# A change to a kernel

A Trainium2 kernel in raw Bass. Each change is traced through the code before it is run; then its result is given, and at the end why.

## The inputs

From the reference program:

~~~python
D_MODEL = 1024
BATCH = 1
SEQ = 512
DEPTH = 2
CHUNK = 64
Q_BLOCK = 128
A_WIDTH = D_MODEL // 2
A_HEADS = 4
A_DK = A_WIDTH // A_HEADS
A_DV = A_WIDTH // A_HEADS
B_WIDTH = D_MODEL - A_WIDTH
B_HEADS = 4
B_HEAD_DIM = B_WIDTH // (2 * B_HEADS)
EVEN_IN = 4 * A_WIDTH + 3 * B_WIDTH
C_HEADS = 16
C_HEAD_DIM = D_MODEL // C_HEADS
ODD_IN = 4 * D_MODEL + C_HEADS
D_FF = -(-8 * D_MODEL // (3 * 256)) * 256
N_EVEN = (DEPTH + 1) // 2
N_ODD = DEPTH // 2
ALPHA = (2 * DEPTH) ** 0.25
BETA = (8 * DEPTH) ** -0.25
MASK_VALUE = -1e30
kernel_name = "hybrid_hgrn2_diffattn_fox_deepnorm"
F32 = jnp.float32
_drawn_inputs = setup_inputs
def setup_inputs(seed: int = 0) -> dict:
    key = jax.random.key(seed)
    ks = jax.random.split(key, 21)
    nrm = lambda k, shape, s: jax.random.normal(k, shape, F32) * s
    d_in = D_MODEL ** -0.5
    return {
        "x": nrm(ks[0], (BATCH, SEQ, D_MODEL), 1.0),
        "even_w_in": nrm(ks[1], (N_EVEN, D_MODEL, EVEN_IN), d_in),
        "even_w_out": nrm(ks[2], (N_EVEN, D_MODEL, D_MODEL), d_in * BETA),
        "hgrn_lb_logits": nrm(ks[3], (N_EVEN, A_WIDTH), 0.1),
        "diff_lq1": nrm(ks[4], (N_EVEN, B_HEAD_DIM), 0.1),
        "diff_lk1": nrm(ks[5], (N_EVEN, B_HEAD_DIM), 0.1),
        "diff_lq2": nrm(ks[6], (N_EVEN, B_HEAD_DIM), 0.1),
        "diff_lk2": nrm(ks[7], (N_EVEN, B_HEAD_DIM), 0.1),
        "hgrn_norm_g": 1.0 + nrm(ks[8], (N_EVEN, A_DV), 0.02),
        "diff_norm_g": 1.0 + nrm(ks[9], (N_EVEN, 2 * B_HEAD_DIM), 0.02),
        "fox_w_in": nrm(ks[10], (N_ODD, D_MODEL, ODD_IN), d_in),
        "fox_w_out": nrm(ks[11], (N_ODD, D_MODEL, D_MODEL), d_in * BETA),
        "fox_b_f": 2.0 + nrm(ks[12], (N_ODD, C_HEADS), 0.1),
        "fox_qnorm_g": 1.0 + nrm(ks[13], (N_ODD, C_HEAD_DIM), 0.02),
        "fox_knorm_g": 1.0 + nrm(ks[14], (N_ODD, C_HEAD_DIM), 0.02),
        "ffn_w1": nrm(ks[15], (DEPTH, D_MODEL, 2 * D_FF), d_in),
        "ffn_w2": nrm(ks[16], (DEPTH, D_FF, D_MODEL), D_FF ** -0.5 * BETA),
        "ln1_g": 1.0 + nrm(ks[17], (DEPTH, D_MODEL), 0.02),
        "ln1_b": nrm(ks[18], (DEPTH, D_MODEL), 0.02),
        "ln2_g": 1.0 + nrm(ks[19], (DEPTH, D_MODEL), 0.02),
        "ln2_b": nrm(ks[20], (DEPTH, D_MODEL), 0.02),
    }
def setup_inputs(seed=0):
    import zlib
    import numpy as np
    out = dict(_drawn_inputs(seed))
    spreads = {}
    factors = {'diff_lq1': 3.054,
     'diff_lk1': 8.0,
     'diff_lq2': 8.0,
     'diff_lk2': 3.491,
     'hgrn_norm_g': 8.0,
     'diff_norm_g': 8.0,
     'fox_b_f': 64.0,
     'fox_qnorm_g': 8.0,
     'fox_knorm_g': 8.0}
    for name, (base, spread) in spreads.items():
        noise = np.random.default_rng([zlib.crc32(name.encode()), seed]).standard_normal(out[name].shape)
        drawn = base * np.exp(spread * noise) if base else spread * noise
        out[name] = __import__('jax').numpy.asarray(drawn.astype(out[name].dtype))
    for name, factor in factors.items():
        out[name] = (out[name] * factor).astype(out[name].dtype)
    return out
~~~

## The kernel

This version passes the check below. Parts that the changes do not touch are left out, as marked.

~~~python
import math
from contextlib import ExitStack
import concourse.bass as bass
from concourse import mybir
F32 = mybir.dt.float32
F32R = mybir.dt.float32r
BF16 = mybir.dt.bfloat16
U16 = mybir.dt.uint16
ALU = mybir.AluOpType
ACT = mybir.ActivationFunctionType
AX_X = mybir.AxisListType.X
P = 128
D = 1024
TS = 512
NT = TS // P
KD = D // P
DEPTH = 2
AH = 4
FH = 16
HD = 64
CHUNK = 64
D_FF = 2816
NF = D_FF // P
ALPHA = (2 * DEPTH) ** 0.25
LAM_INIT = 0.8 - 0.6 * math.exp(-0.3 * 0)
LEVELS = [64, 32, 16, 8, 4, 2, 1]
SLOT = 2048
RAW = 2
RING = 3
PIECES = 4
FOX_LEAD = [("q", 0), ("k", 0), ("v", 0)]
FOX_PARTS = [[("q", 1), ("k", 1), ("v", 2)], [("q", 2), ("k", 2), ("v", 3)], [("q", 3), ("k", 3), ("g", 0)],
             [("g", 1), ("g", 2), ("g", 3)]]
FOX_ORDER = FOX_LEAD + [x for part in FOX_PARTS for x in part]
PAIRS = FH // 2
PART_UNITS = 2 * NT
TINY = 2.0 ** -64
LN_EXP = "natural_log_exp_and_others"
def weight_chunks(w):
    out = []
    def feature_major(stage, m, n0):
        out.append((stage, [(0, m[:, n0:n0 + 256].rearrange("(k p) n -> p k n", p=P), KD, 256)], KD * 256))
    def token_major(stage, m, n0, k0, nk, width=512):
        src = m[k0 * P:(k0 + nk) * P, n0:n0 + width].rearrange("(k p) n -> p k n", p=P)
        out.append((stage, [(0, src, nk, width)], nk * width))
    def columns(stage, m, n0):
        token_major(stage, m, n0, 0, 4)
        token_major(stage, m, n0, 4, 4)
    def tail(l, mixer_out):
        for half in range(2):
            columns(f"out{l}", mixer_out, half * 512)
        for j in range(NF):
            w1 = w["ffn_w1"][l].rearrange("(k p) n -> p k n", p=P)
            out.append((f"up{l}", [(0, w1[:, :, j * P:(j + 1) * P], KD, P),
                                   (KD * P, w1[:, :, D_FF + j * P:D_FF + (j + 1) * P], KD, P)], SLOT))
        for half in range(2):
            k0 = 0
            for nk in ([2, 4, 4, 4, 4, 4], [4, 4, 4, 4, 4, 2])[half]:
                token_major(f"down{l}", w["ffn_w2"][l], half * 512, k0, nk)
                k0 += nk
# ... lines 61 to 88 left out
def build(nc, w, out):
# ... lines 90 to 93 left out
    with ExitStack() as ctx:
        top = [-(-nc.sbuf_base // 32) * 32]
        def at(name, shape, dt, offset):
            return nc.alloc_sbuf_tensor_at(name, shape, dt, offset=offset)
        def place(name, free, dt, size):
            t = at(name, [P, *free], dt, top[0])
            n = size
            for f in free:
                n *= f
            top[0] += -(-n // 32) * 32
            return t
# ... lines 105 to 107 left out
        x_res = place("x_res", [NT, D], F32, 4)
        xT_hi = place("xT_hi", [KD, TS], F32R, 4)
        xT_lo = place("xT_lo", [KD, TS], F32R, 4)
# ... lines 111 to 118 left out
        small = place("small", [48], F32, 4)
# ... lines 120 to 123 left out
        def take(name, free, dt, at_el):
            t = at(name, [P, *free], dt, arena + 4 * at_el)
            n = 1
            for f in free:
                n *= f
            return t, at_el + n
# ... lines 130 to 177 left out
        banks = ctx.enter_context(nc.psum_tensor("banks", [P, 8, 512], F32))
        psum = [banks[:, b, :] for b in range(8)]
        def sem(name):
            return ctx.enter_context(nc.semaphore(name))
        w_loaded = [sem(f"w_loaded{i}") for i in range(RAW)]
        hi_ready, lo_ready, w_used = sem("hi_ready"), sem("lo_ready"), sem("w_used")
        consts_in, out_done = sem("consts_in"), sem("out_done")
        rows_in = [sem(f"norm{l}_rows_in") for l in range(DEPTH)]
        x_in = [sem(f"x{t}_in") for t in range(NT)]
        lam_in, ident_in = sem("lam_in"), sem("ident_in")
        bank_full = [sem(f"bank{b}_full") for b in range(8)]
        freed = {"act": [sem(f"bank{b}_read_act") for b in range(8)],
                 "dve": [sem(f"bank{b}_read_dve") for b in range(8)]}
        act_step, dve_step = sem("act_step"), sem("dve_step")
        T_hi, T_lo = sem("T_hi"), sem("T_lo")
        S = {}
        def named(*names):
            for n in names:
                S[n] = sem(n)
        named("norm_done", "o_ready", "first_in", "first_hi", "first_lo", "oe_normed", "oe_z", "oe_hi", "oe_lo", "od_hi", "od_lo", "var_ready", "root_ready", "silu_done", "h_hi", "h_lo", "h_mul",
              "sig_done", "q_done", "gate_done", "i_done", "bq_done", "bk_done", "bv_done", "ln_arg",
              "ln_done", "decayed", "merge_done", "ms_done", "max_done",
              "exp_done", "mix_done", "pT_done", "lam_arg", "lam_exp", "f_arg", "f_ln", "logf_done",
# ... lines 201 to 203 left out
        PAIR = {(t, t): t for t in range(NT)} | {(0, 1): 4, (2, 3): 5, (0, 2): 6, (0, 3): 7, (1, 2): 8, (1, 3): 9}
        uses, bank_count, last = {}, [0] * 8, [None] * 8
# ... lines 206 to 222 left out
        N_CONSTS = len(consts)
        block = ctx.enter_context(nc.Block())
        def chunk_at(stage, i=0):
            return stage_chunks[stage][i]
        def hi(c, a, n):
            return w_hi[c % RING][:, a:a + n]
        def lo(c, a, n):
            return w_lo[c % RING][:, a:a + n]
        units = []
# ... lines 232 to 251 left out
        D_UNITS = AH * NT
        diff_pieces = [(c, p) for c in (stage_chunks["b_k"][1], *stage_chunks["a_g"]) for p in range(PIECES)]
        def pieces_at(s):
            return diff_pieces[s:s + 1]
        def gate_slot(h):
            return diff_pieces.index((stage_chunks["a_g"][h // 2], 2 * (h % 2) + 1))
        def gate_of(s, lag):
            for h in range(AH):
                if gate_slot(h) + lag == s:
                    return h
            return None
        def keys_at(s):
            for c, p in pieces_at(s) if s >= 0 else []:
                if chunks[c][0] == "b_k" and p % 2 == 1:
                    return groups_of(c)[p // 2]
            return None
        SPARE_BANK_UNIT = len(diff_pieces) - 3
        DIFF_ROUND = {1: stage_chunks["a_g"][1], 4: stage_chunks["out0"][0], 8: stage_chunks["out0"][1],
                      12: stage_chunks["out0"][2], D_UNITS + 2: stage_chunks["out0"][3]}
        def pieces_of(part):
            return [(c, p) for name, i in part for c in stage_chunks[f"fox{name}{i}"] for p in range(PIECES)]
        F_UNITS = PAIRS * NT
        fox_steps = [(piece, None) for piece in pieces_of(FOX_LEAD)]
        for j, part in enumerate(FOX_PARTS):
# ... lines 276 to 282 left out
        SCORE_BANKS = [(5, 6), (5, 7), (6, 7)]
        def heads_at(i):
            if not 0 <= i < len(fox_steps) or fox_steps[i][0] is None:
                return None
            c, p = fox_steps[i][0]
            stage = chunks[c][0]
            if stage[3] not in "qk":
                return None
            part, j = "qk".index(stage[3]), int(stage[4])
            return part, j, p, (2 * j + part) * NT + p
        def values_at(i):
            if not 0 <= i < len(fox_steps) or fox_steps[i][0] is None:
                return None
            c, p = fox_steps[i][0]
            stage = chunks[c][0]
            return (stage, p) if stage[3] == "v" and stage_chunks[stage][-1] == c else None
        def gate_at(i):
            if not 0 <= i < len(fox_steps) or fox_steps[i][0] is None:
                return None
            c, p = fox_steps[i][0]
            stage = chunks[c][0]
            return 2 * int(stage[4]) + p // 2 if stage[3] == "g" and p % 2 == 1 else None
        TURN_LAG = 4
# ... lines 306 to 326 left out
        def nth(kinds, u):
            return sum(1 for k, _, _ in units[:u] if k in kinds)
        MM = ("diag", "level", "near", "far")
        def unit_of(kind, h, n=0):
            return units.index((kind, h, n))
        def groups_of(c):
            stage = chunks[c][0]
            i = stage_chunks[stage].index(c)
            if stage.startswith("foxg"):
                return [(stage, 0), (stage, 1)]
            if stage in ("a_f", "a_q", "a_g", "b_q", "b_k"):
                return [(stage, 2 * i), (stage, 2 * i + 1)]
            if i % 2 == 1:
                return [(stage, t) for t in range(NT)]
            return []
        def targets(ap, b):
            return ap.rearrange("p t (n two b) -> p t n two b", two=2, b=b)[:, :, :, 1, :]
        def segments(h, z):
            if z == 1:
                return fT[:, h, :].rearrange("p (n two) -> p n two", two=2)
            at_el = TS - 2 * TS // z
            return spans[:, h % 2, at_el:at_el + TS // z].rearrange("p (n two) -> p n two", two=2)
        def span_of(h, t):
            at_el = TS - 2 * TS // P + t
            return spans[:, h % 2, at_el:at_el + 1]
        def halves(ap, b):
            return ap.rearrange("p (n two b) -> p n two b", two=2, b=b)
        def silu_buf(j):
            return silu_g[:, j, :]
        def h_buf(j):
            return psum[4 + j % 2]
        @block.tensor
        def _(pe):
            mm = nc.tensor.matmul
            def open_bank(key, bank, reader):
                if last[bank]:
                    who, count = last[bank]
                    pe.wait_ge(freed[who][bank], count)
                read_count[reader][bank] += 1
                bank_count[bank] += 1
                last[bank] = (reader, read_count[reader][bank])
                uses[key] = (bank, bank_count[bank], reader)
                return psum[bank]
            def close_bank(key, ins):
                ins.then_inc(bank_full[uses[key][0]], 1)
            def used_with_bank(c, key):
                chunk_used[c] = (bank_full[uses[key][0]], uses[key][1])
            alone = [0]
            def used_alone(c, ins):
                ins.then_inc(w_used, 1)
                alone[0] += 1
                chunk_used[c] = (w_used, alone[0])
            gid = [0]
            gemm_banks = [4]
            def next_gemm_bank():
                gid[0] += 1
                return (gid[0] - 1) % gemm_banks[0]
            def products(acc, l_hi, l_lo, r_hi, r_lo, first, final):
                mm(acc, l_hi, r_lo, start=first, stop=False)
                mm(acc, l_lo, r_hi, start=False, stop=False)
                return mm(acc, l_hi, r_hi, start=False, stop=final)
            def weights_in(c):
                pe.wait_ge(hi_ready, c + 1)
                pe.wait_ge(lo_ready, c + 1)
            def feature_chunk(c, reader):
                stage, _, _ = chunks[c]
                weights_in(c)
                for j, key in enumerate(groups_of(c)):
                    acc = open_bank(key, next_gemm_bank(), reader)
                    for k in range(KD):
                        a = k * 256 + j * P
                        ins = products(acc[:, :], hi(c, a, P), lo(c, a, P), xT_hi[:, k, :], xT_lo[:, k, :],
                                       k == 0, k == KD - 1)
                        if k == KD // 2 - 1:
                            yield
                    close_bank(key, ins)
                    if j == 1:
                        used_with_bank(c, key)
                    yield
            def token_chunk(c, reader, src_hi, src_lo, k_base, first, final, width=512, places=None):
                stage, _, size = chunks[c]
                nk = size // width
# ... lines 409 to 429 left out
            acc_bank = [None] * NT
            def columns(stage, reader, src_hi=xT_hi, src_lo=xT_lo, places=None):
                a, b = stage_chunks[stage]
                yield from token_chunk(a, reader, src_hi, src_lo, 0, True, False, places=places)
                yield from token_chunk(b, reader, src_hi, src_lo, 4, False, True)
            def drain(pieces):
                for _ in pieces:
                    pass
            def turn_tile(tag, t, src, ready, first_bank, rounds=(0, 1)):
                for r in rounds:
                    if r == rounds[0]:
                        ready()
                    key = (tag, t, r)
                    at_bank = first_bank[r] if isinstance(first_bank, tuple) else first_bank + r - rounds[0]
                    acc = open_bank(key, at_bank, "dve")
                    for j in range(4):
                        f = (4 * r + j) * P
                        ins = nc.tensor.transpose(acc[:, j * P:(j + 1) * P], src[:, t, f:f + P], ident[:, :])
                    close_bank(key, ins)
            def wait_tiles(n):
                pe.wait_ge(T_hi, 2 * n)
                pe.wait_ge(T_lo, 2 * n)
            pe.wait_ge(ident_in, 16)
            for t in range(NT):
                turn_tile("x", t, x_res, lambda: pe.wait_ge(x_in[t], 16), 2 * t)
            turned_tiles = [NT]
            def turn_normed(tag, step, t, bank):
                turn_tile(tag, t, x_res, lambda: pe.wait_ge(S["norm_done"], step * NT + t + 1), bank)
            def even_out():
                a, b, c2, d2 = stage_chunks["out0"]
                rest = token_chunk(b, "dve", xT_hi, xT_lo, 4, False, ("out0", 0))
                begun = {}
                accs = (6, 7, 3, 0)
                def turn(t):
                    turn_tile("o0", t, o_even, lambda: pe.wait_ge(S["o_ready"], t + 1), 2, (1,))
                def begin(t):
                    open_bank(("out0", 1, "acc", t), accs[t], "dve")
                    begun[t] = uses[("out0", 1, "acc", t)]
                    weights_in(c2)
                    tok = slice(t * P, (t + 1) * P)
                    for k in range(4):
                        ins = products(psum[accs[t]][:, :], o_hi_e[:, k, tok], o_lo_e[:, k, tok],
                                       hi(c2, k * 512, 512), lo(c2, k * 512, 512), k == 0, False)
                    if t == NT - 1:
                        used_alone(c2, ins)
                def first(t):
                    pe.wait_ge(S["od_hi"], t + 1)
                    pe.wait_ge(S["od_lo"], t + 1)
                    next(rest)
                src = [(c2, o_hi_e, o_lo_e, 0), (d2, xT_hi, xT_lo, 4)]
                def second(t):
                    acc_bank[t] = begun[t]
                    tail_tile(("out0", 1), t, src, (1,))
                def turn_norm(t, banks):
                    turn_normed("n1_0", 0, t, banks)
# ... lines 485 to 509 left out
            def out_tiles(l, first, src, turn_banks):
                parts = range(len(src))
                def second(t):
                    open_bank((f"out{l}", 1, "acc", t), (2, 3, 0, 1)[t], "dve")
                    acc_bank[t] = uses[(f"out{l}", 1, "acc", t)]
                    tail_tile((f"out{l}", 1), t, src, parts, True)
                def turn(t):
                    turn_normed(f"n1_{l}", 2 * l, t, turn_banks[t])
                first(0)
                first(1)
                second(0)
                second(1)
                first(2)
                turn(0)
                first(3)
                turn(1)
                second(2)
                second(3)
                gemm_banks[0], gid[0] = 4, 2
                turn(2)
                up_product(l, 0, 0)
                turn(3)
                up_product(l, 1, 0)
                turned_tiles[0] += NT
            def fox_out():
                a, b, c2, d2 = stage_chunks["out1"]
                drain(first_out[1])
                rest = token_chunk(b, "dve", xT_hi, xT_lo, 4, False, ("out1", 0))
                def first(t):
                    pe.wait_ge(S["o_hi"], PAIRS - 1 + t + 1)
                    pe.wait_ge(S["o_lo"], PAIRS - 1 + t + 1)
                    next(rest)
                out_tiles(1, first, [(c2, o_hi4, o_lo4, 0), (d2, xT_hi, xT_lo, 4)], ((4, 5), (2, 3), (6, 7), (4, 5)))
            def tail_tile(name, t, parts, which, start=False):
                key = (*name, t)
                acc = psum[acc_bank[t][0]][:, :]
                tok = slice(t * P, (t + 1) * P)
                for n in which:
                    c, src_hi, src_lo, k0 = parts[n]
                    if t == 0:
                        weights_in(c)
                    nk = chunks[c][2] // 512
                    for k in range(nk):
                        ins = products(acc, src_hi[:, k0 + k, tok], src_lo[:, k0 + k, tok],
                                       hi(c, k * 512, 512), lo(c, k * 512, 512),
                                       start and n == 0 and k == 0, n == len(parts) - 1 and k == nk - 1)
                    if n == len(parts) - 1:
                        uses[key] = acc_bank[t]
                        close_bank(key, ins)
                        if t == NT - 1:
                            used_with_bank(c, key)
                    elif t == NT - 1:
                        used_alone(c, ins)
            def down_tiles(l, parts):
                tile = lambda t, which: tail_tile((f"down{l}", 1), t, parts, which)
                if l == 1:
                    for t in range(NT):
                        tile(t, range(3))
                    return
                def turn(t):
                    turn_normed("n2_0", 1, t, 4 + 2 * (t % 2))
# ... lines 571 to 602 left out
            def swiglu(l):
# ... lines 604 to 621 left out
                for i in range(6):
                    pe.wait_ge(S["h_lo"], l * NF + k0 + chunks[cs[i]][2] // 512)
                    drain(token_chunk(cs[i], "dve", hT_hi, hT_lo, k0, i == 0, (f"down{l}", 0) if i == 5 else False))
                    k0 += chunks[cs[i]][2] // 512
# ... lines 626 to 635 left out
            def fox_start(i):
# ... lines 637 to 647 left out
                for half in range(2):
                    if half == 1:
                        wait_tiles(turned_tiles[0] + NT)
                    tok = slice(half * (TS // 2), (half + 1) * (TS // 2))
                    for k in range(KD):
                        ins = products(acc[0:FH, tok], hi(c, k * FH, FH), lo(c, k * FH, FH), xT_hi[:, k, tok],
                                       xT_lo[:, k, tok], k == 0, k == KD - 1)
                close_bank("fox_f", ins)
                used_with_bank(c, "fox_f")
            def opening_chunk(c):
                for part in range(2):
                    tok = slice(part * (TS // 2), (part + 1) * (TS // 2))
                    for j, key in enumerate(groups_of(c)):
                        if part == 0:
                            open_bank(key, next_gemm_bank(), "act")
                        acc = psum[uses[key][0]][:, tok]
                        for k in range(KD):
                            if j == 0 and k % 4 == 0:
                                pe.wait_ge(T_hi, 4 * part + 3 + k // 4)
                                pe.wait_ge(T_lo, 4 * part + 3 + k // 4)
                            if part == 0 and j == 0 and k in (0, 2, 4):
                                pe.wait_ge(S["first_lo"], k // 2 + 1)
                            if part == 0 and j == 0 and k == 6:
                                weights_in(c)
                            a = k * 256 + j * P
                            ins = products(acc, hi(c, a, P), lo(c, a, P), xT_hi[:, k, tok], xT_lo[:, k, tok],
                                           k == 0, k == KD - 1)
                        if part == 1:
                            close_bank(key, ins)
                            if j == 1:
                                used_with_bank(c, key)
            opening_chunk(stage_chunks["a_f"][0])
            for c in stage_chunks["a_f"][1:] + stage_chunks["a_q"]:
                drain(feature_chunk(c, "act"))
            def unit_products(u):
                kind, h, n = units[u]
                if kind in MM:
                    acc = open_bank(("unit", u), 4 + nth((*MM, "value"), u) % 4, "dve")
                    pe.wait_ge(S["decayed"], nth(MM, u) + 1)
                k, q = kT[:, h, :], qT[:, h, :]
# ... lines 688 to 731 left out
            N = D_UNITS
# ... lines 733 to 736 left out
            def turn_gated(h):
                pe.wait_ge(S["oe_normed"], NT)
                acc = open_bank(("oe", h), uses[("a_g", h)][0], "dve")
                for t in range(NT):
                    ins = nc.tensor.transpose(acc[:, t * P:(t + 1) * P], o_even[:, t, h * P:(h + 1) * P], ident[:, :])
                close_bank(("oe", h), ins)
            def diff_values(u):
                h, i = u // NT, u % NT
                if u == 0:
                    pe.wait_ge(S["bv_done"], NT)
                pe.wait_ge(S["pT_done"], u + 1)
                acc = open_bank(("diff", u), uses[("a_g", 2)][0] if u == SPARE_BANK_UNIT else 3, "dve")
                for j in range(i + 1):
                    ins = mm(acc[:, 0:P], pT_diff[:, u % 2, j * P:(j + 1) * P], bv[:, j, h * P:(h + 1) * P],
                             start=j == 0, stop=j == i)
                close_bank(("diff", u), ins)
# ... lines 753 to 789 left out
            def turn_heads(part, j, t, n):
                pe.wait_ge(S["qn_done"], n + 1)
                key = ("heads", n)
                acc = open_bank(key, 3, "act")
                for i in range(2):
                    ins = nc.tensor.transpose(acc[:, i * P:(i + 1) * P], qn[:, n % 3, i * P:(i + 1) * P], ident[:, :])
                close_bank(key, ins)
# ... lines 797 to 817 left out
            def turn_pair(u):
                pe.wait_ge(S["fnorm"], u + 1)
                for m in range(2):
                    acc = open_bank(("fT", u, m), 3 + m, ("act", "dve")[m])
                    for j in range(u % NT + 1):
                        ins = nc.tensor.transpose(acc[:, j * P:(j + 1) * P], p_fox[:, u % 3, m, j * P:(j + 1) * P],
                                                  ident[:, :])
                    close_bank(("fT", u, m), ins)
# ... lines 826 to 877 left out
        def _(sp):
            def load(c, which=slice(None)):
                if c >= RAW:
                    sp.wait_ge(lo_ready, c - RAW + 1)
                for off, src, a, b in chunks[c][1][which]:
                    dst = w_raw[c % RAW][:, off:off + a * b].rearrange("p (a b) -> p a b", a=a)
                    first = c == 0 and off == 0
                    sp.dma_start(dst, src).then_inc(S["first_in"] if first else w_loaded[c % RAW], 16)
            sp.dma_start(ident[:, :], w["c_ident"]).then_inc(ident_in, 16)
            x = w["x"][0].rearrange("(t p) d -> p t d", p=P)
            for t in range(NT):
                if t < 2:
                    load(0, slice(t, t + 1))
                sp.dma_start(x_res[:, t, :], x[:, t, :]).then_inc(x_in[t], 16)
            load(1)
            for dst, src in consts:
                sp.dma_start(dst, src).then_inc(consts_in, 16)
            for dst, src in lam_loads:
                sp.dma_start(dst, src).then_inc(lam_in, 16)
            def ffn_rows(l):
                sp.wait_ge(*chunk_used[stage_chunks[f"down{l}"][6]])
                for i, name in enumerate(("ln2_g", "ln2_b")):
                    sp.dma_start(rows_ffn[:, i, :], w[name][l:l + 1, :].to_broadcast([P, D])).then_inc(rows_in[l], 16)
            for c in range(2, len(chunks)):
                if c == stage_chunks["down0"][-1] + 1:
                    ffn_rows(0)
                for l in range(DEPTH):
                    if c == chunk_at(("out0", "up1")[l]):
                        if l == 0:
                            sp.wait_ge(S["act_free"], 1)
                            sp.wait_ge(S["ms_done"], AH)
                        else:
                            sp.wait_ge(S["fexp"], F_UNITS)
                        for i, name in enumerate(("ln1_g", "ln1_b")):
                            sp.dma_start(norm_rows[2 * l][:, i, :], w[name][l:l + 1, :].to_broadcast([P, D])
                                         ).then_inc(rows_in[l], 16)
                if c == chunk_at("foxk1"):
                    sp.wait_ge(S["c_split"], 1)
                    for k in range(3):
                        sp.dma_start(c_rows[k * FH:(k + 1) * FH, :], c_parts[0:FH, k, :]).then_inc(S["c_in"], 16)
                load(c)
            ffn_rows(1)
            o = out[0].rearrange("(t p) d -> p t d", p=P)
            for t in range(NT - 1):
                sp.wait_ge(S["norm_done"], 3 * NT + t + 1)
                sp.dma_start(o[:, t, :], x_res[:, t, :]).then_inc(out_done, 16)
            sp.wait_ge(S["norm_done"], 4 * NT)
            sp.dma_start(o[:, NT - 1, 0:D // 2], x_res[:, NT - 1, 0:D // 2]).then_inc(out_done, 16)
            sp.wait_ge(out_done, 16 * (NT + 1))
        @block.gpsimd
        def _(pool):
            for c, (_, _, size) in enumerate(chunks):
# ... lines 930 to 933 left out
                for a in range(0, size, 512):
# ... lines 935 to 944 left out
                    if c == 0 and a + n < size:
                        ins.then_inc(S["first_lo"], 1)
                ins.then_inc(lo_ready, 1)
        def reader_of(eng, counts):
            def full(key):
                bank, n, _ = uses[key]
                eng.wait_ge(bank_full[bank], n)
                return psum[bank]
            def chain(ins, s):
                ins.then_inc(s, 1)
                counts[id(s)] = counts.get(id(s), 0) + 1
                eng.wait_ge(s, counts[id(s)])
            return full, chain
        @block.scalar
        def _(act):
# ... lines 960 to 970 left out
            def hi_upto(n):
                while rounded[0] < min(n, len(chunks)):
                    c = rounded[0]
                    act.wait_ge(w_loaded[c % RAW], need[c])
                    if c >= RING:
                        act.wait_ge(*chunk_used[c - RING])
                    size = chunks[c][2]
                    chain(fn(w_hi[c % RING][:, 0:size], w_raw[c % RAW][:, 0:size], ACT.Copy), hi_ready)
                    rounded[0] += 1
            def split_hi(tag, t, rounds=(0, 1)):
                for r in rounds:
                    acc = full((tag, t, r))
                    dst = xT_hi[:, 4 * r:4 * r + 4, t * P:(t + 1) * P]
                    src = acc[:, :].rearrange("p (k n) -> p k n", k=4)
                    if tag == "o0":
                        chain(fn(dst, src, ACT.Copy, scale=gains[:, 1:2]), S["od_hi"])
                    else:
                        chain(fn(dst, src, ACT.Copy), T_hi)
            def root(dst, src, arg_sem, n, done, scale=1.0, bias=0.0):
                act.wait_ge(arg_sem, n)
                step(fn(dst, src, ACT.Ln, scale=scale, bias=bias))
                chain(fn(dst, dst, ACT.Exp, scale=-0.5), done)
            def evac(key, dst, src_fn, func=ACT.Copy, scale=1.0):
                acc = full(key)
                release(fn(dst, src_fn(acc), func, scale=scale), key)
            whole = lambda acc: acc[:, :]
            half = SLOT // 2
            act.wait_ge(S["first_in"], 16)
            chain(fn(w_hi[0][:, 0:half], w_raw[0][:, 0:half], ACT.Copy), S["first_hi"])
            split_hi("x", 0)
            act.wait_ge(w_loaded[0], 16)
            chain(fn(w_hi[0][:, half:SLOT], w_raw[0][:, half:SLOT], ACT.Copy), hi_ready)
            rounded[0] = 1
            for t in range(1, NT):
                split_hi("x", t)
            hi_upto(3)
            act.wait_ge(S["lam_arg"], 1)
            chain(fn(small[:, 0:2], small[:, 0:2], ACT.Exp), S["lam_exp"])
            chain(fn(small[:, 16:20], small[:, 16:20], ACT.Exp), S["lam_exp"])
            def projected(stage, dst, func):
                for h in range(AH):
                    hi_upto(stage_chunks[stage][h // 2] + 3)
                    evac((stage, h), dst[:, h, :], whole, func)
            projected("a_f", kT, ACT.Sigmoid)
# ... lines 1015 to 1018 left out
            def unit_act(u):
                kind, h, n = units[u]
                if kind == "value":
                    acc = full(("value", h))
                    release(fn(o_even[:, :, h * P:(h + 1) * P], acc[:, :].rearrange("p (t n) -> p t n", t=NT),
                               ACT.Copy), ("value", h))
                    for t in range(NT):
                        chain(fn(junk[:, :], o_even[:, t, h * P:(h + 1) * P], ACT.Square,
                                 accum_out=stats[:, t, h:h + 1]), S["ms_done"] if t == NT - 1 else act_step)
# ... lines 1028 to 1048 left out
            N = D_UNITS
# ... lines 1050 to 1135 left out
            def ln_root(step_n, t):
                root(stats[:, t, 14:15], stats[:, t, 13:14], S["ln_arg"], step_n * NT + t + 1, S["ln_done"],
                     bias=eps_ln[:, 0:1])
# ... lines 1139 to 1167 left out
            swiglu_act(0)
            def out_hi(f, tok=slice(0, TS), n=0):
                act.wait_ge(S["o_gated"], f + n + 1)
                dst = o_hi4[:, f, tok] if f < 4 else xT_hi[:, f, tok]
                chain(fn(dst, oT[:, f, tok], ACT.Copy, scale=0.5), S["o_hi"])
            def prob_copy(u):
                n = (u % NT + 1) * P
                acc = full(("fT", u, 0))
                if u >= 2:
                    full(("fv", u - 2))
                release(fn(pT_fox[:, u % 2, 0, 0:n], acc[:, 0:n], ACT.Copy), ("fT", u, 0))
                act.sem_inc(S["fpT_a"], 1)
            def turned_heads(part, j, t, n):
                acc = full(("heads", n))
                dst = qk[:, j % 2, part, :, t * P:(t + 1) * P]
                src = acc[:, 0:256].rearrange("p (k n) -> p k n", k=2)
                release(fn(dst, src, ACT.Copy, scale=gains[:, 4 + part:5 + part]), ("heads", n))
                act.sem_inc(S["qk_done"], 1)
# ... lines 1186 to 1262 left out
            act.wait_ge(S["norm_done"], 4 * NT + 1)
            nc.scalar.dma_start(o[:, NT - 1, D // 2:D], x_res[:, NT - 1, D // 2:D]).then_inc(out_done, 16)
        @block.vector
        def _(dve):
# ... lines 1267 to 1272 left out
            split = [0]
            def split_lo(tag, t, rounds=(0, 1)):
                for r in rounds:
                    split[0] += 1
                    acc = full((tag, t, r))
                    dve.wait_ge(T_hi, split[0])
                    tok = slice(t * P, (t + 1) * P)
                    dst = xT_lo[:, 4 * r:4 * r + 4, tok]
                    high = xT_hi[:, 4 * r:4 * r + 4, tok].bitcast(F32)
                    src = acc[:, :].rearrange("p (k n) -> p k n", k=4)
                    release(tt(dst, src, high, ALU.subtract), (tag, t, r))
                    dve.sem_inc(T_lo, 1)
            def split_mixed(t):
                acc = full(("o0", t, 1))
                dve.wait_ge(S["od_hi"], t + 1)
                tok = slice(t * P, (t + 1) * P)
                ins = stt(xT_lo[:, 4:8, tok], acc[:, :].rearrange("p (k n) -> p k n", k=4), gains[:, 1:2],
                          xT_hi[:, 4:8, tok].bitcast(F32), ALU.mult, ALU.subtract)
                release(ins, ("o0", t, 1))
                dve.sem_inc(S["od_lo"], 1)
            def refine(r, var, tmp):
                step(tt(tmp, r, r, ALU.mult))
                step(tt(tmp, tmp, var, ALU.mult))
                step(ts(tmp, tmp, -0.5, 1.5, ALU.mult, ALU.add))
                step(tt(r, r, tmp, ALU.mult))
            for t in range(NT):
                split_lo("x", t)
            dve.wait_ge(ident_in, 16)
            dve.wait_ge(consts_in, 16 * N_CONSTS)
            dve.wait_ge(lam_in, 16 * len(lam_loads))
            step(v.tensor_copy(ident_bf[:, :], ident[:, :]))
            step(v.memset(eps_ln[:, 0:1], 1e-5))
            step(v.memset(eps_ln[:, 1:2], 1e-6))
            step(v.tensor_copy(fox_mask[:, :], masks_f32[:, 0, :]))
            step(v.tensor_copy(diff_mask[:, :], masks_f32[:, 1, :]))
            step(v.tensor_copy(level_mask[:, :, :], masks_f32[:, 2:n_masks, :]))
# ... lines 1309 to 1334 left out
            def multiplied(kind, h, n=0):
                bank, cnt, _ = uses[("unit", unit_of(kind, h, n))]
                dve.wait_ge(bank_full[bank], cnt)
            def widen(h, z):
                seg = segments(h, z)
                nb = TS // (2 * z)
                q, k = halves(qT[:, h, :], z)[:, :, 1, :], halves(kT[:, h, :], z)[:, :, 0, :]
                tt(q, q, seg[:, :, 0:1].to_broadcast([P, nb, z]), ALU.mult)
                tt(k, k, seg[:, :, 1:2].to_broadcast([P, nb, z]), ALU.mult)
                wide = segments(h, 2 * z).rearrange("p n two -> p (n two)")
                chain(tt(wide, seg[:, :, 0], seg[:, :, 1], ALU.mult), S["decayed"])
# ... lines 1346 to 1388 left out
            def head_roots(n):
                total, r, tmp = stats[:, :, 0:4], stats[:, :, 8:12], stats[:, :, 16:20]
                dve.wait_ge(S["root_ready"], n)
                step(stt(tmp, r, -0.5 / P, r, ALU.mult, ALU.mult))
                step(stt(tmp, total, P * 1e-6, tmp, ALU.add, ALU.mult))
                step(stt(r, tmp, 1.5, r, ALU.add, ALU.mult))
            def norm_heads(t, part, done):
                o = o_even[:, t, 512 * part:512 * (part + 1)].rearrange("p (h d) -> p h d", h=AH)
                chain(tt(o, o, stats[:, t, 8:12].unsqueeze(2).to_broadcast([P, AH, P]), ALU.mult), done)
            U = len(units)
# ... lines 1399 to 1404 left out
            N = D_UNITS
            for s in range(N + 4):
# ... lines 1407 to 1447 left out
                if h is not None:
                    y = a_gate[:, h, :]
                    release(stt(y, full(("oe", h))[:, :], gains[:, 0:1], y, ALU.mult, ALU.mult), ("oe", h))
                    dve.sem_inc(S["oe_z"], 1)
            head_roots(2)
            for t in range(3):
                norm_heads(t, 1, S["o_ready"])
            def add_left(key, t, half):
                xs = x_res[:, t, half * 512:(half + 1) * 512]
                release(stt(xs, xs, ALPHA, full(key)[:, :], ALU.mult, ALU.add), key)
                step(v.bn_stats(stats[:, t, 6 * half:6 * half + 6], xs))
            def norm_tile(tag, name, n, t):
                add_left((*name, 1, t), t, 1)
                st = stats[:, t, :]
                chain(v.bn_aggr(st[:, 12:14], st[:, 0:12]), S["ln_arg"])
                dve.wait_ge(rows_in[n // 2], 32 * (n % 2 + 1))
                gain, bias = (norm_rows[n][:, i, :] for i in range(2))
                xs = x_res[:, t, :]
                step(stt(xs, xs, st[:, 12:13], gain, ALU.subtract, ALU.mult))
                dve.wait_ge(S["ln_done"], n * NT + t + 1)
                r, tmp = st[:, 14:15], st[:, 15:16]
                step(stt(tmp, st[:, 13:14], 1e-5, r, ALU.add, ALU.mult))
                step(stt(tmp, tmp, -0.5, r, ALU.mult, ALU.mult))
                step(stt(r, tmp, 1.5, r, ALU.add, ALU.mult))
                if tag == "n2_1" and t == NT - 1:
                    for cols in (slice(0, D // 2), slice(D // 2, D)):
                        chain(stt(xs[:, cols], xs[:, cols], r, bias[:, cols], ALU.mult, ALU.add), S["norm_done"])
                    return
                chain(stt(xs, xs, r, bias, ALU.mult, ALU.add), S["norm_done"])
# ... lines 1477 to 1512 left out
            def swiglu_dve(l):
                for j in range(NF):
                    dve.wait_ge(S["silu_done"], l * NF + j + 1)
                    if j >= 2:
                        dve.wait_ge(S["h_hi"], l * NF + j - 1)
                    acc = full((f"up{l}", j, 1))
                    release(tt(h_buf(j), silu_buf(j), acc[:, :], ALU.mult), (f"up{l}", j, 1))
                    dve.sem_inc(S["h_mul"], 1)
                    if j >= 1:
                        lo_h(l, j - 1)
                lo_h(l, NF - 1)
                for t in range(NT):
                    add_left((f"down{l}", 0, t), t, 0)
                for t in range(NT):
                    norm_tile(f"n2_{l}", (f"down{l}",), 2 * l + 1, t)
                    if l == 0 and t >= 1:
                        split_lo("n2_0", t - 1)
                if l == 0:
                    split_lo("n2_0", NT - 1)
            def lo_h(l, j):
                dve.wait_ge(S["h_hi"], l * NF + j + 1)
                chain(tt(hT_lo[:, j, :], h_buf(j), hT_hi[:, j, :].bitcast(F32), ALU.subtract), S["h_lo"])
            mixer_tail(0)
            swiglu_dve(0)
            def square_sums(part, j, t, n):
                dve.wait_ge(S["sq_done"], n + 1)
                m = fox_ms[:, n % 2, :, :]
                chain(v.tensor_reduce(m[:, 0, :], sq[:, n % 2, :].rearrange("p (h d) -> p h d", h=4), AX_X, ALU.add),
                      S["qsum"])
            def fox_heads(part, j, t, n):
                m = fox_ms[:, n % 2, :, :]
                dve.wait_ge(S["qroot"], n + 1)
                total, r, tmp = m[:, 0, :], m[:, 1, :], m[:, 2, :]
                step(stt(tmp, r, -0.5 / HD, r, ALU.mult, ALU.mult))
                step(stt(tmp, total, HD * 1e-6, tmp, ALU.add, ALU.mult))
                step(stt(r, tmp, 1.5, r, ALU.add, ALU.mult))
                if n >= 3:
                    full(("heads", n - 3))
                chain(tt(qn[:, n % 3, :].rearrange("p (h d) -> p h d", h=4),
                         q_raw[:, n % 2, :].rearrange("p (h d) -> p h d", h=4),
                         m[:, 1, :].unsqueeze(2).to_broadcast([P, 4, HD]), ALU.mult), S["qn_done"])
            def out_gate(f, src, tok=slice(0, TS)):
                dve.wait_ge(S["g_done"], f + 1)
                return stt(oT[:, f, tok], gT[:, f % 2, tok], 1.0, src, ALU.add, ALU.mult)
            def out_lo(f, tok=slice(0, TS), n=0):
                dve.wait_ge(S["o_hi"], f + n + 1)
                high = o_hi4[:, f, tok] if f < 4 else xT_hi[:, f, tok]
                dst = o_lo4[:, f, tok] if f < 4 else xT_lo[:, f, tok]
                chain(stt(dst, oT[:, f, tok], 0.5, high.bitcast(F32), ALU.mult, ALU.subtract), S["o_lo"])
# ... lines 1562 to 1639 left out
_INS = ["x", "even_w_in", "even_w_out", "hgrn_lb_logits", "diff_lq1", "diff_lk1", "diff_lq2", "diff_lk2",
# ... lines 1641 to 1664 left out
def kernel(**inputs):
# ... lines 1666 to 1671 left out
    for name, a in [(n, inputs[n]) for n in _INS] + list(_constants().items()):
        a = _np.ascontiguousarray(a)
        arrays[f"in_{name}_dram"] = a
        args[name] = nc.dram_tensor(f"in_{name}_dram", a.shape, _mybir.dt.from_np(a.dtype),
                                    kind="ExternalInput").ap()
    out = nc.dram_tensor("out_0_dram", (1, TS, D), F32, kind="ExternalOutput").ap()
# ... lines 1678 to 1681 left out
~~~

## The check

Each version is built for the chip and then run in the instruction-level simulator with its race detector on. The run must end, and the outputs must be finite and agree with the reference within bounds. A version can fail by a data race, a semaphore race, a deadlock, NaN or inf, wrong values, a read of memory that it has not written, or a refusal by the build. The simulator fills memory that was never written with NaN and refuses most reads of bytes that still belong to an earlier tile.

## Change 1, to the kernel above

~~~diff
--- before.py
+++ after.py
@@ -184,6 +184,7 @@
         consts_in, out_done = sem("consts_in"), sem("out_done")
         rows_in = [sem(f"norm{l}_rows_in") for l in range(DEPTH)]
         x_in = [sem(f"x{t}_in") for t in range(NT)]
+        x_right = [sem(f"x{t}_right_in") for t in range(2)]
         lam_in, ident_in = sem("lam_in"), sem("ident_in")
         bank_full = [sem(f"bank{b}_full") for b in range(8)]
         freed = {"act": [sem(f"bank{b}_read_act") for b in range(8)],
@@ -450,8 +451,12 @@
                 pe.wait_ge(T_hi, 2 * n)
                 pe.wait_ge(T_lo, 2 * n)
             pe.wait_ge(ident_in, 16)
-            for t in range(NT):
-                turn_tile("x", t, x_res, lambda: pe.wait_ge(x_in[t], 16), 2 * t)
+            x_banks = ((4, 6), (5, 7), (2, 3), (4, 5))
+            def turn_x(t, rounds=(0, 1)):
+                landed = x_right[t] if rounds == (1,) else x_in[t]
+                turn_tile("x", t, x_res, lambda: pe.wait_ge(landed, 16), x_banks[t], rounds)
+            turn_x(0, (0,))
+            turn_x(1, (0,))
             turned_tiles = [NT]
             def turn_normed(tag, step, t, bank):
                 turn_tile(tag, t, x_res, lambda: pe.wait_ge(S["norm_done"], step * NT + t + 1), bank)
@@ -542,6 +547,8 @@
                 out_tiles(1, first, [(c2, o_hi4, o_lo4, 0), (d2, xT_hi, xT_lo, 4)], ((4, 5), (2, 3), (6, 7), (4, 5)))
             def tail_tile(name, t, parts, which, start=False):
                 key = (*name, t)
+                apart = name == ("down1", 1) and t == NT - 1
+                closing = len(parts) - (2 if apart else 1)
                 acc = psum[acc_bank[t][0]][:, :]
                 tok = slice(t * P, (t + 1) * P)
                 for n in which:
@@ -549,11 +556,21 @@
                     if t == 0:
                         weights_in(c)
                     nk = chunks[c][2] // 512
+                    if n > closing:
+                        for q in range(2):
+                            right = open_bank(("last", q), 6 + q, "dve")
+                            for k in range(nk):
+                                a = k * 512 + 256 * q
+                                ins = products(right[:, 0:256], src_hi[:, k0 + k, tok], src_lo[:, k0 + k, tok],
+                                               hi(c, a, 256), lo(c, a, 256), k == 0, k == nk - 1)
+                            close_bank(("last", q), ins)
+                        used_with_bank(c, ("last", 1))
+                        continue
                     for k in range(nk):
                         ins = products(acc, src_hi[:, k0 + k, tok], src_lo[:, k0 + k, tok],
                                        hi(c, k * 512, 512), lo(c, k * 512, 512),
-                                       start and n == 0 and k == 0, n == len(parts) - 1 and k == nk - 1)
-                    if n == len(parts) - 1:
+                                       start and n == 0 and k == 0, n == closing and k == nk - 1)
+                    if n == closing:
                         uses[key] = acc_bank[t]
                         close_bank(key, ins)
                         if t == NT - 1:
@@ -655,27 +672,42 @@
                 close_bank("fox_f", ins)
                 used_with_bank(c, "fox_f")
             def opening_chunk(c):
-                for part in range(2):
+                keys = groups_of(c)
+                for key in keys:
+                    open_bank(key, next_gemm_bank(), "act")
+                def quarter(j, part, k0, nk=KD // 2):
                     tok = slice(part * (TS // 2), (part + 1) * (TS // 2))
-                    for j, key in enumerate(groups_of(c)):
-                        if part == 0:
-                            open_bank(key, next_gemm_bank(), "act")
-                        acc = psum[uses[key][0]][:, tok]
-                        for k in range(KD):
-                            if j == 0 and k % 4 == 0:
-                                pe.wait_ge(T_hi, 4 * part + 3 + k // 4)
-                                pe.wait_ge(T_lo, 4 * part + 3 + k // 4)
-                            if part == 0 and j == 0 and k in (0, 2, 4):
-                                pe.wait_ge(S["first_lo"], k // 2 + 1)
-                            if part == 0 and j == 0 and k == 6:
-                                weights_in(c)
-                            a = k * 256 + j * P
-                            ins = products(acc, hi(c, a, P), lo(c, a, P), xT_hi[:, k, tok], xT_lo[:, k, tok],
-                                           k == 0, k == KD - 1)
-                        if part == 1:
-                            close_bank(key, ins)
-                            if j == 1:
-                                used_with_bank(c, key)
+                    acc = psum[uses[keys[j]][0]][:, tok]
+                    for k in range(k0, k0 + nk):
+                        if part == 0 and j == 0 and k in (0, 2, 4):
+                            pe.wait_ge(S["first_lo"], k // 2 + 1)
+                        if part == 0 and j == 0 and k == 6:
+                            weights_in(c)
+                        a = k * 256 + j * P
+                        ins = products(acc, hi(c, a, P), lo(c, a, P), xT_hi[:, k, tok], xT_lo[:, k, tok],
+                                       k == 0, k == KD - 1)
+                    return ins
+                def split_parts(n):
+                    pe.wait_ge(T_hi, n)
+                    pe.wait_ge(T_lo, n)
+                split_parts(2)
+                quarter(0, 0, 0)
+                turn_x(0, (1,))
+                turn_x(1, (1,))
+                quarter(1, 0, 0)
+                split_parts(4)
+                quarter(0, 0, 4)
+                turn_x(2)
+                turn_x(3)
+                quarter(1, 0, 4)
+                for j, key in enumerate(keys):
+                    if j == 0:
+                        split_parts(7)
+                    quarter(j, 1, 0)
+                    if j == 0:
+                        split_parts(8)
+                    close_bank(key, quarter(j, 1, 4))
+                used_with_bank(c, keys[1])
             opening_chunk(stage_chunks["a_f"][0])
             for c in stage_chunks["a_f"][1:] + stage_chunks["a_q"]:
                 drain(feature_chunk(c, "act"))
@@ -885,9 +917,12 @@
                     sp.dma_start(dst, src).then_inc(S["first_in"] if first else w_loaded[c % RAW], 16)
             sp.dma_start(ident[:, :], w["c_ident"]).then_inc(ident_in, 16)
             x = w["x"][0].rearrange("(t p) d -> p t d", p=P)
-            for t in range(NT):
-                if t < 2:
-                    load(0, slice(t, t + 1))
+            load(0, slice(0, 1))
+            for cols in (slice(0, D // 2), slice(D // 2, D)):
+                for t in range(2):
+                    sp.dma_start(x_res[:, t, cols], x[:, t, cols]).then_inc(x_in[t] if cols.start == 0 else x_right[t], 16)
+            load(0, slice(1, 2))
+            for t in range(2, NT):
                 sp.dma_start(x_res[:, t, :], x[:, t, :]).then_inc(x_in[t], 16)
             load(1)
             for dst, src in consts:
@@ -997,12 +1032,15 @@
             half = SLOT // 2
             act.wait_ge(S["first_in"], 16)
             chain(fn(w_hi[0][:, 0:half], w_raw[0][:, 0:half], ACT.Copy), S["first_hi"])
-            split_hi("x", 0)
+            split_hi("x", 0, (0,))
+            split_hi("x", 1, (0,))
             act.wait_ge(w_loaded[0], 16)
             chain(fn(w_hi[0][:, half:SLOT], w_raw[0][:, half:SLOT], ACT.Copy), hi_ready)
             rounded[0] = 1
-            for t in range(1, NT):
-                split_hi("x", t)
+            split_hi("x", 0, (1,))
+            split_hi("x", 1, (1,))
+            split_hi("x", 2)
+            split_hi("x", 3)
             hi_upto(3)
             act.wait_ge(S["lam_arg"], 1)
             chain(fn(small[:, 0:2], small[:, 0:2], ACT.Exp), S["lam_exp"])
@@ -1295,8 +1333,11 @@
                 step(tt(tmp, tmp, var, ALU.mult))
                 step(ts(tmp, tmp, -0.5, 1.5, ALU.mult, ALU.add))
                 step(tt(r, r, tmp, ALU.mult))
-            for t in range(NT):
-                split_lo("x", t)
+            for r in range(2):
+                for t in range(2):
+                    split_lo("x", t, (r,))
+            split_lo("x", 2)
+            split_lo("x", 3)
             dve.wait_ge(ident_in, 16)
             dve.wait_ge(consts_in, 16 * N_CONSTS)
             dve.wait_ge(lam_in, 16 * len(lam_loads))
@@ -1456,10 +1497,21 @@
                 xs = x_res[:, t, half * 512:(half + 1) * 512]
                 release(stt(xs, xs, ALPHA, full(key)[:, :], ALU.mult, ALU.add), key)
                 step(v.bn_stats(stats[:, t, 6 * half:6 * half + 6], xs))
+            def add_last(key, t):
+                left = x_res[:, t, 512:1024]
+                release(stt(left, left, ALPHA, full(key)[:, :], ALU.mult, ALU.add), key)
+                for q in range(2):
+                    xs = x_res[:, t, 512 + 256 * q:768 + 256 * q]
+                    release(tt(xs, xs, full(("last", q))[:, 0:256], ALU.add), ("last", q))
+                    step(v.bn_stats(small[:, 12 + 6 * q:18 + 6 * q], xs))
             def norm_tile(tag, name, n, t):
-                add_left((*name, 1, t), t, 1)
                 st = stats[:, t, :]
-                chain(v.bn_aggr(st[:, 12:14], st[:, 0:12]), S["ln_arg"])
+                if tag == "n2_1" and t == NT - 1:
+                    add_last((*name, 1, t), t)
+                    chain(v.bn_aggr(st[:, 12:14], small[:, 0:24]), S["ln_arg"])
+                else:
+                    add_left((*name, 1, t), t, 1)
+                    chain(v.bn_aggr(st[:, 12:14], st[:, 0:12]), S["ln_arg"])
                 dve.wait_ge(rows_in[n // 2], 32 * (n % 2 + 1))
                 gain, bias = (norm_rows[n][:, i, :] for i in range(2))
                 xs = x_res[:, t, :]
@@ -1523,6 +1575,9 @@
                 lo_h(l, NF - 1)
                 for t in range(NT):
                     add_left((f"down{l}", 0, t), t, 0)
+                if l == 1:
+                    for q in range(2):
+                        step(v.bn_stats(small[:, 6 * q:6 * q + 6], x_res[:, NT - 1, 256 * q:256 * (q + 1)]))
                 for t in range(NT):
                     norm_tile(f"n2_{l}", (f"down{l}",), 2 * l + 1, t)
                     if l == 0 and t >= 1:
~~~

### Trace

1. The diff, hunk by hunk.
- `x_right`: two new semaphores.
- PE opening: `turn_x`, `x_banks = ((4, 6), (5, 7), (2, 3), (4, 5))`; only round 0 of tiles 0, 1 is turned up front.
- `tail_tile`: `apart`, `closing`; the last chunk of ("down1", 1), t = 3, goes to banks 6, 7, columns 0:256, keys ("last", q).
- `opening_chunk`: both banks opened first; products cut into `quarter`s, interleaved with `turn_x`; waits `T_hi`/`T_lo` 2, 4, 7, 8.
- SP: tiles 0, 1 of `x_res` load in column halves on `x_in`/`x_right`; `load(0, slice(1, 2))` moves behind them.
- ACT `split_hi` and DVE `split_lo`: new order.
- DVE: `add_last`, `bn_stats` into `small[:, 0:24]`, `bn_aggr` over it.

2. Loads. `x_in[0..1]` each get one DMA (columns 0:512), `x_right[0..1]` one each (512:1024), all waited at 16. Round r reads `f = (4 * r + j) * P`: round 0 columns 0:512, round 1 columns 512:1024. `turn_x(t, (1,))` has `r == rounds[0]`, so `ready()` waits `x_right[t]`. Tiles 2, 3 use default rounds and `x_in`, a whole row. `first_in` and `w_loaded[0]` keep one DMA each for chunk 0; `act.wait_ge(w_loaded[0], 16)` still matches. One semaphore per DMA closes this.

3. Split order and counts. PE closes (0,0) bank 4, (1,0) bank 5, (0,1) bank 6, (1,1) bank 7, (2,0) bank 2, (2,1) bank 3, (3,0) bank 4, (3,1) bank 5. ACT and DVE both follow this order, so `T_hi`, `T_lo` and `split[0]` run 1..8 alike, and `dve.wait_ge(T_hi, split[0])` keeps DVE off a bank until ACT has read it.
- `split_parts(2)`: k 0..3, tokens 0:256, read by `quarter(0, 0, 0)` and `quarter(1, 0, 0)`.
- `split_parts(4)`: k 4..7, tokens 0:256.
- `split_parts(7)`: (2,0) is 5, (3,0) is 7; k 0..3, tokens 256:512.
- `split_parts(8)`: (2,1) is 6, (3,1) is 8.
The total stays 8, so later `wait_tiles` counts are unchanged. Each read has its count.

4. Weights in the opening. `first_lo` waits at k = 0, 2, 4 need 1, 2, 3, one per 512 columns of chunk 0 (`a + n < size`: a = 0, 512, 1024). `quarter(1, 0, 0)` reads up to 3·256 + 256 = 1024, covered by `first_lo` ≥ 2, waited in `quarter(0, 0, 0)`. k = 4, 5 reach 1536 under count 3; k = 6 calls `weights_in(c)`. `quarter(1, 0, 4)` follows that. The pool's own waits are left out.

5. Can the interleave deadlock? ACT: first half of `w_hi[0]`, splits (0,0), (1,0), then `w_loaded[0]` (a DMA with no wait for c = 0), second half, then `full(("x", 0, 1))`. PE reaches `turn_x(0, (1,))` after `quarter(0, 0, 0)`, which needs `T` ≥ 2 and `first_lo` ≥ 2, both fed by ACT work that precedes its blocking wait. `first_lo` ≥ 3 and `hi_ready` ≥ 1 depend on the second-half copy, issued before `split_hi("x", 0, (1,))`. `turn_x(3)` reopens banks 4, 5 and waits `freed["dve"]` count 1, released by `split_lo` of (0,0), (1,0), done before `T_lo` = 2. No cycle forms.

6. PSUM in the opening. `gid` starts at 0, so keys take banks 0, 1; turns use 2..7. Does a `start=True` clear an open group? The Trainium skill, "PSUM — Partial Sum Buffer", states that a first matmul clears the written-bits of its own whole bank only, on the 32-partition quadrants that it writes. Bank 0: part 0 starts at k = 0, continues at k = 4 after work in other banks, ends at k = 7; only then does part 1 start. Bank 1 likewise: `quarter(1, 0, 4)` precedes `quarter(1, 1, 0)`. The clear leaves part 0's data intact. Banks 2, 3 serve the next `a_f` chunk after `open_bank` waits `freed["dve"]`. Accumulation holds.

7. `tail_tile` with `apart`. `range(3)` gives three parts, `closing` = 1. At t = 3: n = 0 accumulates and calls `used_alone`; n = 1 sets `stop` at its last k, closes the bank, `used_with_bank`; n = 2 takes the new branch. `alone` rises once instead of twice; `chunk_used` stores the pairs, so waiters follow. All other names have `closing = len(parts) - 1`, and `n > closing` never holds. Chunk 2's weights were waited at t = 0. `hi(c, k * 512 + 256 * q, 256)` gives output columns 256q.., matching `x_res[:, t, 512 + 256 * q:768 + 256 * q]`. Each q has its own bank and `start` at k = 0.

8. Are banks 6, 7 free? `h_buf` occupies `psum[4 + j % 2]`, banks 4, 5; `acc_bank` is set in lines left out. `open_bank` waits for the last registered reader: `turn_banks[2] = (6, 7)` of `out_tiles(1)`, released by DVE earlier, or a later user in `swiglu`, left out. Neither printed reader stands behind `add_last` on DVE, so the wait is met.

9. `add_last`. `stt` writes `left` = ALPHA·x + chunks 0..1 of the tail group; `tt` adds the last chunk with one PSUM input and one SBUF input at partition 0, which is legal. `tt` reads what `stt` wrote on the same engine, and `bn_stats` reads what `tt` wrote. The Trainium skill, "VectorE: DVE Perf Modes", warns that such a read needs a semaphore. DVE's `release` body is left out. The printed `split_lo` follows `release` with `dve.sem_inc(T_lo, 1)`, a sequencer instruction that signals completion only if `release` already waited on its own increment, as `chain` does; on that reading both reads are ordered. `step` guards `bn_stats` before `bn_aggr`.

10. Statistics. `small` is [P, 48]. Columns 0:12 are written in `swiglu_dve(1)` over x columns 0:512, after `add_left` of half 0 and its `step`; columns 12:24 in `add_last`. All 24 are written before `bn_aggr`: four groups of 256 elements, equal counts. Does `small[:, 0:24]` still serve anyone? Printed users are ACT's `Exp` on 0:2 and 16:20 at the start, chained on `lam_exp`; `gains` and `eps_ln` are other names. Further users would lie in lines left out. `ln_arg` still rises once per tile, so `ln_root` and `norm_done` counts are unchanged.

11. Weighing. No printed line gives a certain fault. The riskiest new accesses are the PE writes to banks 6, 7, closed by `pe.wait_ge(freed[who][bank], count)` in `open_bank`, and the `stt`→`tt` pair in `add_last`, which rests on `release`. A race there is possible, wrong values through `small` less so. The forecast is a pass.

Verdict before the run: it passes the check (chance of passing: 80 in 100).

### Result

The version passed the check. It also gave the right result on a Trainium2 chip.

## Why change 1 passed

A near version was refused by the build:

~~~text
AssertionError: I-8003: 2 semaphore updates (bank1_full, w_used) on one instruction; bass accepts 1. The compiler would reject w_used. Put w_used on a later instruction.
  line 586, in down_tiles: tile(t, range(3))
  line 583, in <lambda>: tile = lambda t, which: tail_tile((f"down{l}", 1), t, parts, which)
  line 581, in tail_tile: used_alone(c, ins)
  line 377, in used_alone: ins.then_inc(w_used, 1)
~~~

From that version to this one:

~~~diff
--- before.py
+++ after.py
@@ -548,5 +548,6 @@
             def tail_tile(name, t, parts, which, start=False):
                 key = (*name, t)
-                closing = len(parts) - (2 if name == ("down1", 1) and t == NT - 1 else 1)
+                apart = name == ("down1", 1) and t == NT - 1
+                closing = len(parts) - (2 if apart else 1)
                 acc = psum[acc_bank[t][0]][:, :]
                 tok = slice(t * P, (t + 1) * P)
@@ -556,5 +557,5 @@
                         weights_in(c)
                     nk = chunks[c][2] // 512
-                    if name == ("down1", 1) and t == NT - 1 and n == len(parts) - 1:
+                    if n > closing:
                         for q in range(2):
                             right = open_bank(("last", q), 6 + q, "dve")
@@ -570,8 +571,5 @@
                                        hi(c, k * 512, 512), lo(c, k * 512, 512),
                                        start and n == 0 and k == 0, n == closing and k == nk - 1)
-                    if n == closing < len(parts) - 1:
-                        uses[key] = acc_bank[t]
-                        close_bank(key, ins)
-                    if n == len(parts) - 1:
+                    if n == closing:
                         uses[key] = acc_bank[t]
                         close_bank(key, ins)
~~~

The tightest place was the new tail of `tail_tile` for `("down1", 1)` at t = 3. There are three parts and `closing` = 1, so the accumulator bank closes one chunk early. The last matmul of part n = 1 must report both "bank full" and "weights of this chunk used". The rule comes from the message: bass accepts one semaphore update per instruction.

In the near version `if n == closing < len(parts) - 1:` ran `close_bank(key, ins)`, adding `bank1_full`. The following `if n == len(parts) - 1:` was false at n = 1, so `elif t == NT - 1: used_alone(c, ins)` added `w_used` to the same matmul, I-8003. The kernel before the change was safe because closing and last part coincided, so one `if`/`elif` pair gave each matmul one update.

This version restores that with the single `if n == closing:`. It calls `close_bank`, then `used_with_bank(c, key)`, which adds no increment and only records `(bank_full[...], count)` in `chunk_used`; the `elif` is skipped. Part n = 2 leaves by `continue`, after one `close_bank` per q and `used_with_bank(c, ("last", 1))`. The Trainium skill, "TensorE: Matmul & The Clock Gate", states that matmuls finish in program order, so bank 7's increment also covers q = 0's reads of that chunk.

The trace in hindsight. One step misstates a value without changing the verdict: step 9 gives `left` as ALPHA·x plus chunks 0..1 of the tail group, but `down_tiles` calls `tail_tile` with `start` false, so the bank also holds the earlier chunks of this half, which has six in all. The other steps hold. Step 7 decided it: n = 0 takes `used_alone`, n = 1 takes `close_bank` with `used_with_bank`, and `alone` rises once instead of twice. It ran the right branches but did not name the one-update-per-instruction limit that this routing satisfies. Steps 4, 8, 9 and 10 rested on left-out lines: the pool's waits, other users of banks 6 and 7, DVE's `release`, and further users of `small[:, 0:24]`. The pass with the race detector on settles those doubts for the check: no race reported and no wrong value from the `stt`→`tt` read in `add_last`, no live data lost in `small`, no deadlock in the opening interleave. The chip run separately gave the right result.

To carry over. When a change in raw Bass moves the point at which an accumulation group closes, list the `then_inc` calls that land on the last matmul of each branch for the special tile; each matmul may carry one update, so a second event has to reuse that semaphore's count or sit on another instruction.
